# A change to a kernel

A Trainium2 kernel in Tile. Each change is traced through the code before it is run; then its result is given, and at the end why.

## The inputs

From the reference program:

~~~python
D_MODEL = 1024
BATCH = 1
SEQ = 1024
DEPTH = 2
N_MIXERS = 2
N_HEADS = 8
QK_HEAD_DIM = 128
V_HEAD_DIM = 128
KV_RANK = 256
IDX_HEADS = 8
IDX_HEAD_DIM = 64
TOPK_MAX = 256
Q_BLOCK = 128
A_IN = N_HEADS * QK_HEAD_DIM + KV_RANK + IDX_HEADS * IDX_HEAD_DIM + IDX_HEAD_DIM + IDX_HEADS
GMLP_HALF = 2 * D_MODEL
GMLP_GROUPS = 8
GMLP_GROUP_DIM = GMLP_HALF // GMLP_GROUPS
CHUNK = 128
D_FF = -(-8 * D_MODEL // (3 * 256)) * 256
N_MOD = 6
EPS = 1e-6
N_A = (DEPTH + 1) // 2
N_B = DEPTH // 2
kernel_name = 'hybrid_dsa_gmlp_swiglu_adaln'
_drawn_inputs = setup_inputs
def setup_inputs(seed: int = 0) -> dict:
    key = jax.random.key(seed)
    ks = jax.random.split(key, 24)
    f32 = jnp.float32
    nrm = lambda k, shape, s: jax.random.normal(k, shape, f32) * s
    D = D_MODEL
    return {
        'x': nrm(ks[0], (BATCH, SEQ, D), 1.0),
        'c': nrm(ks[1], (BATCH, D), 1.0),
        'mod_w': nrm(ks[2], (DEPTH, D, N_MOD * D), 0.5 * D ** -0.5),
        'mod_b': nrm(ks[3], (DEPTH, N_MOD * D), 0.02),
        'norm_mix_g': 1.0 + nrm(ks[4], (DEPTH, D), 0.02),
        'norm_ffn_g': 1.0 + nrm(ks[5], (DEPTH, D), 0.02),
        'a_w_in': nrm(ks[6], (N_A, D, A_IN), D ** -0.5),
        'a_g_kv': 1.0 + nrm(ks[7], (N_A, KV_RANK), 0.02),
        'a_g_kidx': 1.0 + nrm(ks[8], (N_A, IDX_HEAD_DIM), 0.02),
        'a_b_kidx': nrm(ks[9], (N_A, IDX_HEAD_DIM), 0.02),
        'a_w_uk': nrm(ks[10], (N_A, N_HEADS, QK_HEAD_DIM, KV_RANK), QK_HEAD_DIM ** -0.5),
        'a_w_uv': nrm(ks[11], (N_A, N_HEADS, KV_RANK, V_HEAD_DIM), KV_RANK ** -0.5),
        'a_w_o': nrm(ks[12], (N_A, N_HEADS * V_HEAD_DIM, D), (N_HEADS * V_HEAD_DIM) ** -0.5),
        'b_w_in': nrm(ks[13], (N_B, D, 2 * GMLP_HALF), D ** -0.5),
        'b_ln_g': 1.0 + nrm(ks[14], (N_B, GMLP_HALF), 0.02),
        'b_ln_b': nrm(ks[15], (N_B, GMLP_HALF), 0.02),
        'b_w_s': nrm(ks[16], (N_B, GMLP_GROUPS, CHUNK, CHUNK), 0.5 * CHUNK ** -0.5),
        'b_b_s': 1.0 + nrm(ks[17], (N_B, GMLP_GROUPS, CHUNK), 0.1),
        'b_w_out': nrm(ks[18], (N_B, GMLP_HALF, D), GMLP_HALF ** -0.5),
        'ffn_w_gate': nrm(ks[19], (DEPTH, D, D_FF), D ** -0.5),
        'ffn_w_up': nrm(ks[20], (DEPTH, D, D_FF), D ** -0.5),
        'ffn_w_down': nrm(ks[21], (DEPTH, D_FF, D), D_FF ** -0.5),
        'final_g': 1.0 + nrm(ks[22], (D,), 0.02),
    }
def setup_inputs(seed=0):
    import zlib
    import numpy as np
    out = dict(_drawn_inputs(seed))
    spreads = {}
    factors = {'norm_mix_g': 6.774,
     'norm_ffn_g': 6.822,
     'a_g_kv': 8.0,
     'a_g_kidx': 8.0,
     'a_b_kidx': 8.0,
     'b_ln_g': 47.854,
     'b_ln_b': 47.556,
     'final_g': 8.227,
     'b_b_s': 3.395}
    for name, (base, spread) in spreads.items():
        noise = np.random.default_rng([zlib.crc32(name.encode()), seed]).standard_normal(out[name].shape)
        drawn = base * np.exp(spread * noise) if base else spread * noise
        out[name] = __import__('jax').numpy.asarray(drawn.astype(out[name].dtype))
    for name, factor in factors.items():
        out[name] = (out[name] * factor).astype(out[name].dtype)
    return out
~~~

## The kernel

This version passes the check below. Parts that the changes do not touch are left out, as marked.

~~~python
from contextlib import ExitStack
import concourse.bass as bass
import concourse.tile as tile
from concourse import mybir
from concourse.masks import make_identity
from concourse._compat import with_exitstack
F32 = mybir.dt.float32
F32R = mybir.dt.float32r
BF16 = mybir.dt.bfloat16
I32 = mybir.dt.int32
I16 = mybir.dt.int16
U16 = mybir.dt.uint16
AF = mybir.ActivationFunctionType
ALU = mybir.AluOpType
PSUM = bass.MemoryType.PSUM
DRAM = bass.MemoryType.DRAM
P = 128
D = 1024
T = 1024
KT = 8
CW = 512
NH = 8
NB = 8
TOPK = 256
FT = 22
GE = 16
EPS = 1e-6
NEG = -3.0e38
ATT_SCALE = 128 ** -0.5
IDX_SCALE = (8 ** -0.5) * (64 ** -0.5)
RG = {'w': 2, 'k': 5, 'k0': 2, 'v': 2, 'v0': 3, 'q': 4, 'pT': 5}
TK = (((1, 0), (0, 0)), ((1, 1), (0, 1)))
EV = 0
EVT = {(0, 0): 1, (1, 1): 2, (1, 6): 1}
WOF = 1
OFI = {12: 2, 15: 2, 14: 8}
SEQ = ['i2', 'i3', 'i4', 'p0', 'i5', 'i6', 'i7', 'p1']
FO = ['q0', 'q1', 'w', 'c0', 'c1', 'q2', 'q3', 'q4', 'q5', 'q6', 'q7']
KTS = 4
RATE = {2: 0.5, 3: 0.5, 4: 0.5, 5: 0.5, 6: 0.8, 7: 0.95}
CPP = 1
PASS = ((0, 4), (4, 4))
RB = 1
SEQ0 = ['l', 's14']
PH = 1
PHB = (3, 4, 5, 6, 7)
BEG = ['c', 'x0', 'm0', 'i', 'q0', 'm1', 'x1', 's0', 'a0', 's1', 'q1', 'm2', 'a1', 'b0', 'm3', 'q2', 'b1', 'a2', 'm4', 'm5', 'b2', 'b3', 'q3', 'm6', 'b4', 'm7', 'a5', 'a3', 'b5', 'b6', 'a7', 'a4', 'b7', 'a6']
PED = (0,)
QPA = 2
K1 = 8
QWR = 1
SQPL = ((1, 2),)
PIN = 1
KWF = 0
QF = 1
WL = ()
QL = ()
MDW = 1024
MDA = 1
MDP = [(0, 4), (0, 6), (0, 9), (0, 12), (0, 15)]
FIL = {8: 2, 9: 2, 10: 2, 11: 2, 12: 3, 13: 2, 14: 1, 15: 3, 6: 0, 7: 0}
PAT = ('ssssv', 'ssssv', 'sssvs')
QREV = 0
FILP = 0
LOCK = {(5, 1): 0, (3, 3): 1}
SQO = ((0, 1, 2, 3, 4, 5, 6, 7), (4, 5, 6, 7, 0, 1, 2, 3))
BST = False
FB = (0, 1)
TP = ((0, 1, 2, 3, 4, 5, 6, 7), (3, 7))
FPG = 0
ON_ACT = (2, 3, 4)
HI_ACT = (1, 2, 5)
SCT_L = ()
LO_POOL = (1, 2, 5)
LO2_POOL = (0, 2)
SKEW = 6
YS = (2, 5, 9)
ML = 0
PIECES = [4, 4, 3]
PIECES_G = [4, 4]
FIRST = ['13', '12', '11', '10', 'A0', 'A2', 'A3', 'A1', 'x0', 'x2', 'x3', 'x1', '21', '20', '23', 'p1', '22', 'B1', 'B0', 'B2', 'B3', 'x4', 'x6', 'x5', 'x7']
FIRST_O = ['13', '10', '11', 'A2', 'A3', 'x0', 'x3', 'A1', '12', 'x2', 'A0', 'x1', 'p1', '20', '23', 'B3', '21', 'B1', '22', 'B2', 'B0', 'x5', 'x4', 'x7', 'x6']
AHEAD = {4: [("A", i) for i in range(4)], 5: [("1", i) for i in range(4)], 3: [(w, i) for w in "2B" for i in range(4)]}
GS_P = (1,)
GL_P = (0, 2)
WS_P = (0, 2)
WL_P = (1,)
FM2 = (3,)
FORD = (6, 1, 7)
DGW = 1
SQP = (0, 1, 2)
ZY = ((0, 0, 3), (0, 1, 0), (0, 1))
MXA = ((0, 1, 0), (0, 1, 1), (1, 0, 0), (1, 0, 1), (1, 1, 0), (1, 1, 1))
MIX0 = 8
ZORD = ((4, 2, 3, 1, 5, 7, 6), (4, 2, 3, 1, 6, 5, 7))
ZLD = ({0: ((1, 1), (1, 0)), 1: ((0, 0),), 3: ((0, 1),), 6: ((1, 0),)}, {0: ((1, 1), (1, 0)), 1: ((0, 0),), 4: ((0, 1),)})
MM2 = (3,)
MORD = (6, 1, 7)
PF_F = {3: 12, 2: 12, 7: 12, 6: 8, 5: 2}
PF_G = {4: 4, 2: 4, 7: 4, 1: 4, 3: 2, 6: 12}
VN_DVE = 1
V_MODB, V_NMIX, V_NFFN, V_FIN, V_GKV, V_LNG, V_LNB, V_N = 0, 96, 112, 128, 136, 138, 154, 170
@with_exitstack
def trunk(ctx, tc, xT, c, modT, vec, kgb, w_idx, w_q, w_a, wuk, wuv, wo, wg, wu, wd,
          bwu, bwv, bwo, bws, bbs, outT):
    nc = tc.nc
    PE, DVE, ACT, POOL, SP = nc.tensor, nc.vector, nc.scalar, nc.gpsimd, nc.sync
    cst = ctx.enter_context(tc.tile_pool(name="cst", bufs=1))
    pg = ctx.enter_context(tc.tile_pool(name="pg", bufs=37))
    wrp = ctx.enter_context(tc.tile_pool(name="wrp", bufs=2))
    wsp = ctx.enter_context(tc.tile_pool(name="wsp", bufs=8))
    tmp = ctx.enter_context(tc.tile_pool(name="tmp", bufs=4))
    sm = ctx.enter_context(tc.tile_pool(name="sm", bufs=4))
    psa = ctx.enter_context(tc.tile_pool(name="psa", bufs=4, space=PSUM))
    psb = ctx.enter_context(tc.tile_pool(name="psb", bufs=4, space=PSUM))
    drm = ctx.enter_context(tc.tile_pool(name="drm", bufs=1, space=DRAM))
    def page(name, dt=F32):
        return pg.tile([P, 1024], dt, name=name, tag="pg")
    def t2(name, dt=F32):
        return tmp.tile([P, CW], dt, name=name, tag="t2")
    def pa(name):
        return psa.tile([P, CW], F32, name=name, tag="pa")
    def pb(name):
        return psb.tile([P, CW], F32, name=name, tag="pb")
    def hl(name, full=False):
        t = pg.tile([P, 2, CW], F32R, name=name, tag="pg")
        return (t[:, 0, :], t[:, 1, :], t) if full else (t[:, 0, :], t[:, 1, :])
    def f(ap):
        return ap.bitcast(F32)
    def split_w(src, n, name, pool=None, eng=None, rpool=None, pin=False):
        pl_, tag = pool or (wsp, "ws")
        rp, rtag = rpool or (wrp, "wr")
        r = rp.tile([P, 1024], F32, name=name + "r", tag=rtag)
        d = SP.dma_start(r[:, :n], src)
        if pin:
            tc.keep_in_program_order(d)
        h = pl_.tile([P, 1024], F32R, name=name + "h", tag=tag)
        l = pl_.tile([P, 1024], F32R, name=name + "l", tag=tag)
        ACT.copy(h[:, :n], r[:, :n])
        (eng or DVE).tensor_sub(l[:, :n], r[:, :n], f(h[:, :n]))
        return h, l
    def raw_w(src, n, name, pool=None, pin=False):
        pl_, tag = pool or (wsp, "ws")
        r = pl_.tile([P, 1024], F32, name=name, tag=tag)
        d = SP.dma_start(r[:, :n], src)
        if pin:
            tc.keep_in_program_order(d)
        return r
    def slices(t, n, w=P):
        return [t[:, k * w:(k + 1) * w] for k in range(n)]
    def kslices(hl, n, w=P):
        h, l = hl
        return [(h[:, k * w:(k + 1) * w], l[:, k * w:(k + 1) * w]) for k in range(n)]
    def mm3(ps, st, mv, first, last, run=False):
        sh, sl = st
        mh, ml = mv
        PE.matmul(ps, sh, mh, start=first, stop=False, skip_group_check=run)
        PE.matmul(ps, sh, ml, start=False, stop=False, skip_group_check=run)
        PE.matmul(ps, sl, mh, start=False, stop=last, skip_group_check=run)
    def acc_mm(ps, sts, mvs):
        n = len(sts)
        for i in range(n):
            mm3(ps, sts[i], mvs[i], i == 0, i == n - 1)
    def evac(ps, hi, lo):
        ACT.copy(hi, ps)
        DVE.tensor_sub(lo, ps, f(hi))
    SUM_ENG = {1: POOL, 2: POOL, 5: DVE, 6: POOL, 7: POOL}
    LO_ENG = {1: DVE, 2: DVE, 3: DVE, 4: POOL, 5: DVE, 6: DVE, 7: POOL}
    UA_ENG = POOL
    VL_ENG = POOL
    ident = cst.tile([P, P], F32, name="ident")
    make_identity(nc, ident)
    identr = cst.tile([P, P], F32R, name="identr")
    ACT.copy(identr, ident)
    ones = cst.tile([P, P], F32, name="ones")
    DVE.memset(ones, 1.0)
    V = cst.tile([P, V_N], F32, name="V")
    cact = page("cact")
    eps = cst.tile([P, 1], F32, name="eps")
    POOL.memset(eps, EPS)
    csl = cst.tile([P, KT], F32, name="csl")
# ... lines 182 to 184 left out
    def c_load():
        for i in range(2):
            p = pa("cb_ps")
            for k in range(4):
                PE.matmul(p[:, k * P:(k + 1) * P], csl[:, 4 * i + k:4 * i + k + 1].to_broadcast([P, P]), ident,
                          start=True, stop=True)
            ACT.copy(cact[:, i * CW:(i + 1) * CW], p)
    def sq_table():
        d = sm.tile([P, 1], F32, name="dq")
        ACT.activation(d, eps, AF.Sqrt)
    modv = [cst.tile([P, 48], F32, name=f"modv{l}") for l in range(2)]
    asc = [[cst.tile([P, KT], F32, name=f"asc{l}{s}") for s in range(2)] for l in range(2)]
    def mod_dot(l, j, m=None):
        if m is None:
            m = wrp.tile([P, 1024], F32, name="md", tag="wr")
        SP.dma_start(m, modT[l, j])
        dot = sm.tile([P, 1], F32, name="dot")
# ... lines 202 to 212 left out
        else:
            DVE.scalar_tensor_tensor(m, m, 1.0, cact, op0=ALU.mult, op1=ALU.mult, accum_out=dot)
        DVE.tensor_add(modv[l][:, j:j + 1], dot, V[:, V_MODB + 48 * l + j:V_MODB + 48 * l + j + 1])
    def mod_a(l, s, k):
        gcol = (V_NFFN if s else V_NMIX) + 8 * l + k
        j = 24 * s + 8 + k
        DVE.scalar_tensor_tensor(asc[l][s][:, k:k + 1], modv[l][:, j:j + 1], 1.0, V[:, gcol:gcol + 1],
                                 op0=ALU.add, op1=ALU.mult)
    last_sqrt = [None]
    def rsqrt_small(v, n):
        s = sm.tile([P, 8], F32, name="rs_s")
        last_sqrt[0] = ACT.activation(s[:, :n], v, AF.Sqrt)
        y0 = sm.tile([P, 8], F32, name="rs_y0")
        DVE.reciprocal(y0[:, :n], s[:, :n])
        t = sm.tile([P, 8], F32, name="rs_t")
        DVE.tensor_mul(t[:, :n], y0[:, :n], y0[:, :n])
        DVE.scalar_tensor_tensor(t[:, :n], t[:, :n], -0.5, v, op0=ALU.mult, op1=ALU.mult)
        y = sm.tile([P, 8], F32, name="rs_y")
        DVE.scalar_tensor_tensor(y[:, :n], t[:, :n], 1.5, y0[:, :n], op0=ALU.add, op1=ALU.mult)
        return y
    def rstd_bcast(xs, n_feat, acc=None, sqs=None, mid=None, pp=None, sqp=None, bst=BST, order=range(KT)):
        pp = pp or pb
        st = pp("st")
        if sqp is not None:
            acc, sqs = sqp
            xs = [xs[k] for k in order]
            sqs = [sqs[k % len(sqs)] for k in range(KT)]
        elif acc is None:
            acc = t2("acc")
        for k, x in enumerate(xs):
            if k == 0:
                ACT.activation(acc, x, AF.Square)
            else:
                sq = sqs[k] if sqs else t2("sq")
                ACT.activation(sq, x, AF.Square)
                DVE.tensor_add(acc, acc, sq)
        v = sm.tile([P, 8], F32, name="var")
        for b in range(4):
            pe_st = PE.matmul(st[:, b:b + 1], acc[:, b * P:(b + 1) * P], ones[:, 0:1], start=True, stop=True)
        if mid is not None:
            next(mid)
        DVE.tensor_scalar(v[:, :4], st[:, :4], 1.0 / n_feat, EPS, op0=ALU.mult, op1=ALU.add)
        y = rsqrt_small(v[:, :4], 4)
        rb = pp("rb")
        if bst:
            for b in range(4):
                pe_rb = PE.matmul(rb[:, b * P:(b + 1) * P], y[:, b:b + 1].to_broadcast([P, P]), ident, start=True, stop=True)
            pe_chain[:] = [pe_st, pe_rb]
            return rb
        dg = tmp.tile([P, CW], F32, name="dg", tag="wt", bufs=2) if DGW else t2("dg")
        DVE.tensor_mul(dg.rearrange("p (b t) -> p b t", b=4), ident[:, None, :].to_broadcast([P, 4, P]),
                       y[:, :4, None].to_broadcast([P, 4, P]))
        pe_rb = PE.matmul(rb, ones, dg, start=True, stop=True)
        pe_chain[:] = [pe_st, pe_rb]
        return rb
    sqpg, pe_chain = {}, []
    def sq_get(ch):
        h = [sqpg[c][:, i * CW:(i + 1) * CW] for c in (ch, 2) for i in range(2) if c in sqpg]
        return h[0], [h[1]] + ([h[2 + ch]] if len(h) > 2 else [])
    def norm_k(x, rb, a, sh, k, ch):
        xr = t2("xr")
        DVE.tensor_mul(xr, x, rb)
        h = h_all[k][ch]
        ACT.activation(h, xr, AF.Identity, scale=a[:, k:k + 1], bias=sh[:, k:k + 1])
        return h
    x0 = [page("x0") for _ in range(KT)]
    h_all = [page("h") for _ in range(KT)]
    h_all = [(t[:, :CW], t[:, CW:]) for t in h_all]
    rbs = page("rbs")
    acc0 = page("acc0")
    sq0 = [page("sq0") for _ in range(2)]
    for t in [rbs, acc0, cact] + sq0:
        POOL.memset(t[:, 0:1], 0.0)
    def x_load(ch):
        for k in range(KT):
            SP.dma_start(x0[k][:, ch * CW:(ch + 1) * CW], xT[k, :, ch * CW:(ch + 1) * CW])
    def x_stat(ch):
        cs = slice(ch * CW, ch * CW + CW)
        ps = pb("st")
        acc = acc0[:, cs]
        for k in range(KT):
# ... lines 294 to 299 left out
        v = sm.tile([P, 8], F32, name="var")
        DVE.tensor_scalar(v[:, :4], ps[:, :4], 1.0 / D, EPS, op0=ALU.mult, op1=ALU.add)
        y = rsqrt_small(v[:, :4], 4)
        rb = pa("rb")
        for b in range(4):
            PE.matmul(rb[:, b * P:(b + 1) * P], y[:, b:b + 1].to_broadcast([P, P]), ident, start=True, stop=True)
        ACT.copy(rbs[:, cs], rb)
    dots = []
    def mod_first(k):
# ... lines 309 to 313 left out
        if not dots:
            dots.append(pa("dot_ps"))
        for e, j in enumerate((8 + k, k)):
            m = page("md")
            SP.dma_start(m, modT[0, j])
            d = dots[0][:, 2 * k + e:2 * k + e + 1]
            for i in range(KT):
                PE.matmul(d, m[:, i * P:(i + 1) * P], csl[:, i:i + 1], start=i == 0, stop=i == KT - 1)
            DVE.tensor_add(modv[0][:, j:j + 1], d, V[:, V_MODB + j:V_MODB + j + 1])
        mod_a(0, 0, k)
    wis, wqi = [], [None] * KT
    h0 = [[None] * KT for _ in range(2)]
    with tc.issue_after(silu.ins):
        sq_table()
    for t in BEG:
# ... lines 329 to 336 left out
        elif t[0] in "ab":
            k, ch = int(t[1]), int(t[0] == "b")
            cs = slice(ch * CW, ch * CW + CW)
            h0[ch][k] = norm_k(x0[k][:, cs], rbs[:, cs], asc[0][0], modv[0][:, 0:8], k, ch)
        elif t[0] == "i":
            wis += slices(raw_w(w_idx, 8 * 72, "wi", pool=(pg, "pg")), KT, 72)
# ... lines 343 to 345 left out
    kwp = [psa.tile([P, CW], F32, name="kw_ps", tag="pa") for _ in range(2)]
    qip = {(i, 0): pa("qi_ps") for i in range(QPA)}
    for i in range(4):
        qip[i, 1] = pb("qi_ps")
    Q0 = 256
    def q_in(t, ch):
        return t[:, Q0:] if ch == 0 else t
    def kw_mm(k):
        for ch in range(2):
            PE.matmul(kwp[ch][:72], wis[k], h0[ch][k], start=k == 0, stop=k == KT - 1)
    def qi_mm(i, ch, k):
        n = CW if ch else CW - Q0
        PE.matmul(qip[i, ch][:, :n], wqi[k][i], q_in(h0[ch][k], ch), start=k == 0, stop=k == KT - 1)
# ... lines 359 to 367 left out
    for ch in range(2):
# ... lines 369 to 371 left out
    def q_slot(h, ch):
        if ch == 0:
            return qiA[h // 4][:, (h % 4) * 256:(h % 4 + 1) * 256]
        return qiB[h // 2][:, (h % 2) * CW:(h % 2 + 1) * CW]
    def q_out(i, ch, p):
        n = CW if ch else CW - Q0
        q0, q1 = q_slot(2 * i, ch), q_slot(2 * i + 1, ch)
        ACT.copy(q0[0:64], p[0:64, :n])
        DVE.tensor_sub(q0[64:128], p[0:64, :n], f(q0[0:64]))
        ACT.copy(q1[64:128], p[64:128, :n])
        DVE.tensor_sub(q1[0:64], p[64:128, :n], f(q1[64:128]))
    def q_fin():
        for (i, ch), p in qip.items():
            for k in range(K1, KT):
                qi_mm(i, ch, k)
            q_out(i, ch, p)
        for i in range(QPA, 4):
            p = pa("qi_ps")
            for k in range(KT):
                PE.matmul(p[:, :CW - Q0], wqi[k][i], q_in(h0[0][k], 0), start=k == 0, stop=k == KT - 1)
            q_out(i, 0, p)
    wc = []
    def wc_load():
        wc[:] = [slices(raw_w(w_a[8 + i], 1024, "wc", pin=PIN), KT) for i in range(2)]
    q_d = drm.tile([NH, P, T], F32, name="q_d")
    o_d = drm.tile([NH, P, T], F32, name="o_d")
    k_d = drm.tile([NH, P, 2, 768], F32, name="k_d")
    v_d = drm.tile([NH // 2, P, 2, 1536], F32, name="v_d")
    WQ = {}
    def q_load(h):
        if h < NH:
            WQ[h] = slices(raw_w(w_a[h], 1024, "wq", pin=PIN and h == 0), KT)
    gate = [None]
    def pe_step(p, w, mv, k):
        with (tc.issue_after(gate[0].ins) if gate[0] is not None else ExitStack()):
            PE.matmul(p, w[k], mv[k], start=k == 0, stop=k == KT - 1)
    def q_proj(h):
        w = WQ[h]
        q = wsp.tile([P, 1024], F32, name="qT", tag="ws")
        for ch in range(2):
            p = pb("q_ps")
            for k in range(KT):
                pe_step(p, w, h0[ch], k)
# ... lines 415 to 423 left out
    def ckv_chunk(ch):
        cs = slice(ch * CW, ch * CW + CW)
        craw = page("cr").rearrange("p (a t) -> p a t", a=2)
        for i in range(2):
            p = pb("c_ps")
            for k in range(KT):
                pe_step(p, wc[i], h0[ch], k)
# ... lines 431 to 434 left out
        ACT.copy(craw[:, 1, :], p)
        rb = rstd_bcast([craw[:, i, :] for i in range(2)], 256, pp=pa if CPP else pb, bst=True)
        for i in range(2):
            cr = craw[:, i, :]
            DVE.scalar_tensor_tensor(cr, cr, V[:, V_GKV + i:V_GKV + i + 1], rb, op0=ALU.mult, op1=ALU.mult)
            ACT.copy(ckv[i][0][:, cs], cr)
            POOL.tensor_sub(ckv[i][1][:, cs], cr, f(ckv[i][0][:, cs]))
        yield
    mod_q = [(0, j) for j in range(16, 48)] + [(1, j) for j in range(48)]
    def filler(n=3, pages=False):
        for _ in range(n):
            if mod_q:
                mod_dot(*mod_q.pop(0), page("md") if pages else None)
    def mod_need(l, j):
        while mod_q and mod_q[0] < (l, j):
            filler(1)
    def side():
        for t in FO:
            if t == "w":
                wc_load()
            elif t[0] == "f":
                filler(int(t[1:]), FPG)
            else:
                yield from (ckv_chunk if t[0] == "c" else q_proj)(int(t[1]))
    side_work = side()
    credit = [0.0]
    def pump(c, g=None):
        credit[0] += c
        gate[0] = g
        while credit[0] >= 1:
            credit[0] -= 1
            next(side_work, None)
        gate[0] = None
    def emit(seq):
        for t in seq:
            if t == "l":
                q_load(0)
            elif t[0] == "s":
                pump(int(t[1:]))
            elif t[0] == "i":
                idx_scores(int(t[1]))
            elif t[0] == "p":
                for _ in topk_prep(groups[int(t[1])]):
                    pass
# ... lines 479 to 483 left out
    for ch in range(2):
        p = pa("kn_ps")
        for b in range(4):
            PE.transpose(p[:, b * 72:(b + 1) * 72], kw[:72, (ch * 4 + b) * P:(ch * 4 + b + 1) * P], ident[:72, :72])
# ... lines 488 to 490 left out
    mv = cst.tile([P, NB, 2], F32, name="mv")
    for b in range(NB):
        st6 = sm.tile([P, 6], F32, name="st6")
        DVE.bn_stats(st6, kn[:, b, 0:64])
        DVE.bn_aggr(mv[:, b, :], st6)
    kv_ = sm.tile([P, NB], F32, name="kvar")
# ... lines 497 to 506 left out
    aw = cst.tile([P, NB, 8], F32, name="aw")
    sg = cst.tile([P, NB, 8], F32, name="sg")
# ... lines 509 to 512 left out
    for ch in range(2):
        p = pa("kT_ps")
        for b in range(4):
            kt_ = PE.transpose(p[:, b * P:(b + 1) * P], kdup[:, (ch * 4 + b) * P:(ch * 4 + b + 1) * P], ident)
# ... lines 517 to 535 left out
    for qbs in ((3, 2, 1, 0), (5, 4), (7, 6)):
        t = pg.tile([P, 2048], BF16, name="bias", tag="pg")
# ... lines 538 to 551 left out
    PADD = POOL
    def idx_scores(qb):
        n = (qb + 1) * P
        s_ = sc[qb]
        for s0 in range(0, n, CW):
# ... lines 557 to 559 left out
            e = t2("se")[:, :w] if np_ else None
            order = list(range(8 - np_))
            for i in range(np_):
                order.insert(2 * i, 8 - np_ + i)
            first = {0: True, 1: True}
            for h in order:
                p = pa("lg_ps")
                c0 = (qb - 4) * P if qb >= 4 else (qb - 2) * P
                q = q_slot(h, qb // 4)[:, c0:c0 + P]
                PE.matmul(p[:, :w], q, kiH[:, s0:s0 + w], start=True, stop=False)
                lg_ = PE.matmul(p[:, :w], q, kiL[:, s0:s0 + w], start=False, stop=True)
                pump(RATE[qb] * w / CW, lg_)
                on = h >= 8 - np_
# ... lines 573 to 576 left out
                if first[on]:
                    if on:
                        POOL.tensor_scalar(o, r[:, :w], g, None, op0=ALU.mult)
                    else:
                        DVE.tensor_scalar(o, r[:, :w], g, 0.0, op0=ALU.mult, op1=ALU.add)
                    first[on] = False
                elif on:
                    POOL.tensor_scalar(r[:, :w], r[:, :w], g, None, op0=ALU.mult)
# ... lines 585 to 590 left out
    er = tmp.tile([P, 1024], BF16, name="er", tag="wt", bufs=2).rearrange("p (o n) -> p o n", o=1)
    names = ("cnt", "sgn", "need", "thr", "hikey", "lokey", "mul", "off")
    R_ = {}
    G_ = {}
    for g in groups:
        G_[g] = {n: cst.tile([P, 3], F32, name=f"{n}{g[0]}") for n in names}
        for q, i in enumerate(g):
            R_[i] = {n: t[:, q:q + 1] for n, t in G_[g].items()}
    def mask_diag(qb, fill):
        dgn = sc[qb][:, qb * P:(qb + 1) * P]
        POOL.affine_select(out=dgn, in_=dgn, compare_op=ALU.is_ge, fill=fill, base=0,
                           pattern=[[-1, P]], channel_multiplier=1)
    def views(i):
        qb = blocks[i]
        n = (qb + 1) * P
        ne = wide.get(qb, n)
        hk = bias[qb].bitcast(I16)
        lo = sc[qb].bitcast(U16).rearrange("p (n u) -> p n u", u=2)[:, :, 0]
        hi = sc[qb].bitcast(I16).rearrange("p (n u) -> p n u", u=2)[:, :, 1]
        half = pages[qb].bitcast(U16)
        return n, hk, lo, hi, half[:, :n], half[:, ne:ne + n]
    def search(g, keys, res):
        G = G_[g]
# ... lines 614 to 645 left out
    def topk_high(g):
        DVE.memset(G_[g]["thr"], -0.5)
        yield from search(g, lambda i: keys_[blocks[i]], "hikey")
    def topk_low(g):
        G = G_[g]
# ... lines 651 to 683 left out
    def chain(st_):
        for w, g in st_:
            yield from (topk_high if w else topk_low)(groups[g])
# ... lines 687 to 690 left out
    def ring(name, n):
        if name not in rings:
            rings[name] = [[pg.tile([P, 2, CW], F32R, name="rg" + name, tag="pg") for _ in range(n)], 0]
        r = rings[name]
        t = r[0][r[1] % n]
        r[1] += 1
        return t[:, 0, :], t[:, 1, :], t
    def split_pg(src, n, name, eng=None):
        r = wrp.tile([P, 1024], F32, name=name + "r", tag="wr")
        SP.dma_start(r[:, :n], src)
        h, l, _ = ring("w", RG["w"])
        ACT.copy(h[:, :n], r[:, :n])
        (eng or POOL).tensor_sub(l[:, :n], r[:, :n], f(h[:, :n]))
        return h, l
    K, VV = {}, {}
    def flat(t):
        return t.rearrange("p a t -> p (a t)")
    def evac_pool(p, hi, lo, mode):
        w = p.shape[-1]
        r = t2("er")
        ACT.copy(r[:, :w], p)
        if mode == 1:
            ACT.copy(hi, p)
        else:
            POOL.tensor_copy(hi, r[:, :w])
        POOL.tensor_sub(lo, r[:, :w], f(hi))
    def evac2(p, hi, lo):
        evac_pool(p, hi, lo, EV) if EV else evac(p, hi, lo)
    def prep(h, ps_):
# ... lines 720 to 730 left out
        if ps_ == 2:
            POOL.dma_start(kt[:, :, :o], k_d[h, :, :, CW:CW + o])
        p = pa("k_ps")
        acc_mm(p[:, :tw], wk, [(a[:, cs], b[:, cs]) for a, b in ckv])
        evac2(p[:, :tw], kh[:, o:o + tw], kl[:, o:o + tw])
# ... lines 736 to 739 left out
        if h % 2 == 0:
# ... lines 741 to 751 left out
            for b2 in range(nq // 2):
                p = pa("v_ps")
                for s in range(2):
                    b = qb0 + 2 * b2 + s
# ... lines 756 to 769 left out
    def scores(ps_, q, KK, Sp):
        qb0, nq = PASS[ps_]
        qh, ql = q
        den = sm.tile([P, 4], F32, name="den")
# ... lines 774 to 776 left out
        for qs in (range(nq - 1, -1, -1) if QREV and ps_ else range(nq)):
            qb = qb0 + qs
            n = (qb + 1) * P
            if n > CW or qs in (0, 3):
                S = wsp.tile([P, 1024], F32, name="S", tag="ws")
# ... lines 782 to 784 left out
            S_ = S[:, off:off + n]
            Sq[qs] = S_
            nm = sm.tile([P, 4], F32, name="nm")
            for ci, s0 in enumerate(range(0, n, CW)):
                w_ = min(CW, n - s0)
                kh, kl = KK[ci]
                p = pa("s_ps")
                mm3(p[:, :w_], (qh[:, qs * P:(qs + 1) * P], ql[:, qs * P:(qs + 1) * P]),
                    (kh[:, :w_], kl[:, :w_]), True, True)
# ... lines 794 to 800 left out
    def values(h, ps_, VT, Sp):
# ... lines 802 to 806 left out
        rd = sm.tile([P, 4], F32, name="rd")
        DVE.reciprocal(rd[:, :nq], den[:, :nq])
        rdh, rdl = [sm.tile([P, 4], F32R, name=n) for n in ("rdh", "rdl")]
        DVE.tensor_copy(rdh[:, :nq], rd[:, :nq])
        DVE.tensor_sub(rdl[:, :nq], rd[:, :nq], f(rdh[:, :nq]))
        if not RB:
            dg = tmp.tile([P, CW], F32, name="dgo", tag="wt", bufs=2)
            POOL.tensor_mul(dg[:, :tw].rearrange("p (b t) -> p b t", b=nq), ident[:, None, :].to_broadcast([P, nq, P]),
                            rd[:, :nq, None].to_broadcast([P, nq, P]))
        po = pa("o_ps")
        for sg in range(0, nsb, per):
            p = pb("pt_ps")
            ph, pl, _ = ring("pT", RG["pT"])
            rg = []
            for j in range(per):
# ... lines 822 to 826 left out
                rg.append((j * tw + q0 * P, (j + 1) * tw))
            cp = [(0, CW)] if per == 2 and rg[1][0] == tw else rg
            for c0, c1 in cp:
                md = EVT.get((ps_, sg))
# ... lines 831 to 837 left out
                vo = (sb % 4) * 256 + (h % 2) * P
                vh, vl = VT[sb // 4]
                mm3(po[:, c0 - j * tw:tw], (vh[:, vo:vo + P], vl[:, vo:vo + P]),
                    (ph[:, c0:c1], pl[:, c0:c1]), sb == 0, sb == nsb - 1)
            yield
        rb = pb("rdb")
        if RB:
            for b in range(nq):
                for i, r in enumerate((rdh, rdl)):
                    PE.matmul(rb[:, b * P:(b + 1) * P], r[:, b:b + 1].to_broadcast([P, P]), identr,
                              start=i == 0, stop=i == 1)
        else:
            PE.matmul(rb[:, :tw], ones, dg[:, :tw], start=True, stop=True)
        o = t2("o")
        ACT.copy(o[:, :tw], po[:, :tw])
        DVE.tensor_mul(o[:, :tw], o[:, :tw], rb[:, :tw])
        SP.dma_start(o_d[h, :, qb0 * P:qb0 * P + tw], o[:, :tw])
    x1 = [None] * KT
    def residual(ps, xk, ch, gate, src=None):
        cs = slice(ch * CW, ch * CW + CW)
        DVE.scalar_tensor_tensor(xk[:, cs], ps, gate, (xk[:, cs] if src is None else src), op0=ALU.mult, op1=ALU.add)
    g_d = drm.tile([FT, P, T], F32, name="g_d")
    def mv_new():
        return {j: [] for j in range(1, 8)}
    def part(raw, op, other, eng, eng2):
        hi, lo = hl("mv")
        if op is None:
            s = raw
        else:
            s = t2("ms")
            eng.tensor_tensor(s, raw, other, op=op)
        ACT.copy(hi, s)
        eng2.tensor_sub(lo, s, f(hi))
        return hi, lo
    def norm_raw(x, rb, a, sh, k, h):
        xr = t2("xr")
        DVE.tensor_mul(xr, x, rb)
        ACT.activation(h, xr, AF.Identity, scale=a[:, k:k + 1], bias=sh[:, k:k + 1])
    def moving(xp, ch, a, sh, B, mid=None, pp=None, m2=(), order=(1, 6, 7)):
        cs = slice(ch * CW, ch * CW + CW)
        rb = rstd_bcast([x[:, cs] for x in xp], D, mid=mid, pp=pp, sqp=sq_get(ch), order=SQO[ch])
        for k in range(4):
            for i in range(2):
                q = (2 * i + ch, k // 2)
                if k % 2 == 0:
                    B[q] = page("hq")
                r = B[q][:, (k % 2) * CW:(k % 2 + 1) * CW]
                B[2 * i + ch, "abcd", k] = r
                norm_raw(xp[k + 4 * i][:, cs], rb, a, sh, k + 4 * i, r)
            a_, b_, c_, d_ = [B.get((j, "abcd", k)) for j in range(4)]
            if ch == 0:
                B[2].append(part(a_, None, None, None, POOL if k % 2 else DVE))
                B[4].append(part(c_, ALU.subtract, a_, POOL, POOL if k % 2 else DVE))
            else:
                B[3].append(part(b_, ALU.subtract, d_, DVE, DVE))
                B[5].append(part(d_, None, None, None, POOL))
            if mid is not None and k in m2:
                next(mid)
        if ch:
            for j in order:
                x, y = {1: (0, 3), 6: (0, 1), 7: (2, 3)}[j]
                for k in range(4):
                    B[j].append(part(B[x, "abcd", k], ALU.add, B[y, "abcd", k],
                                     POOL if k == 1 else DVE, POOL if k % 2 else DVE))
    x_d = [drm.tile([KT, P, T], F32, name="x_d") for _ in range(2)]
    def x_save(x, ch):
        cs = slice(ch * CW, ch * CW + CW)
        for k in range(KT):
            SP.dma_start(x_d[0][k, :, cs], x[k][:, cs])
    def out_win(src, wsrc, gate, x, pieces, xsrc=None, first=None, hook=None):
        starts = [2 * sum(pieces[:i]) for i in range(len(pieces))]
        raw = {}
        def load(pi, what, i):
            n, s = pieces[pi], starts[pi]
            t = page("wraw" if what in "AB" else "graw")
            raw[pi, what, i] = t
            if what in "12":
                for c0 in range(0, T, T if xsrc is None else CW):
                    c1 = c0 + (T if xsrc is None else CW)
                    SP.dma_start(t[:, c0:c1], src[s + i + (n if what == "2" else 0)][:, c0:c1])
            else:
                for h, (mo, ko) in enumerate(((0, 0), (4, n)) if what == "A" else ((0, n), (4, 0))):
                    SP.dma_start(t[:, h * CW:h * CW + n * P], wsrc(i + mo, s + ko, n))
        todo = [t for t in (first or FIRST) if t[0] not in "12" or int(t[1]) < pieces[0]]
        pre = {}
        def x_get(m):
            x[m] = page("x1")
            SP.dma_start(x[m], (x_d[0] if xsrc is None else xsrc)[m])
        def prep(pi, j):
            if pi < len(pieces) and (pi, j) not in pre:
                pre[pi, j] = (mv_prep(pi, j), w_prep(pi, j))
        def fetch(n):
            for _ in range(n):
                if todo:
                    t = todo.pop(0)
                    if t[0] == "x":
                        if t[1] == "0":
                            x[:] = [None] * KT
                        x_get(int(t[1]))
                    elif t[0] == "p":
                        prep(0, int(t[1]))
                    else:
                        load(0, t[0], int(t[1]))
        def eng(tab, i):
            return POOL if i in tab else DVE
        def halves(pi, what, i, n=CW):
            t = raw.get((pi, what, i))
            return (t[:, :n], t[:, CW:CW + n]) if t is not None else (None, None)
        def split(t, s, n, e):
            ACT.copy(t[:, 0, :n], s)
            e.tensor_sub(t[:, 1, :n], s, f(t[:, 0, :n]))
            return t[:, 0], t[:, 1]
        def mv_prep(pi, j):
            n = pieces[pi]
            r = []
            for i in range(n):
# ... lines 954 to 961 left out
                t = pg.tile([P, 2, CW], F32R, name="gm", tag="pg")
# ... lines 963 to 966 left out
        def w_prep(pi, j):
            n = pieces[pi] * P
            r = []
            for m in range(4):
                (a11, a22), (a12, a21) = halves(pi, "A", m, n), halves(pi, "B", m, n)
                s = {1: a11, 2: a12, 7: a11, 4: a22, 5: a21, 3: a12}.get(j)
                if j == 6:
                    eng(WS_P, m).tensor_sub(a11, a11, a21)
                    s = tmp.tile([P, CW], F32, name="wsum", tag="wt", bufs=2)[:, :n]
                    eng(WS_P, m).tensor_sub(s, a22, a11)
                t = wsp.tile([P, 2, CW], F32R, name="wst", tag="ws")
                h, l = split(t, s, n, eng(WL_P, m))
                if j == 6:
                    eng(WS_P, m).tensor_sub(a12, a12, s)
                    eng(WS_P, m).tensor_add(a21, a21, a22)
                r.append([(h[:, k * P:(k + 1) * P], l[:, k * P:(k + 1) * P]) for k in range(pieces[pi])])
            return r
        ORD = (1, 2, 6, 7, 4, 5, 3)
        DST = {1: (0, 0), 2: (0, 0), 6: (0, 1), 7: (4, 1), 4: (4, 0), 5: (4, 1), 3: (0, 1)}
        def run():
            fetch(len(todo))
            for pi, n in enumerate(pieces):
                last = pi == len(pieces) - 1
                if last:
                    for q in SQP:
                        sqpg[q] = page("sqp")
                        POOL.memset(sqpg[q][:, 0:1], 0.0)
                X = [pa("d_ps") for _ in range(4)]
                Z = None
                for o, j in enumerate(ORD):
                    prep(pi, j)
                    if o < 6:
                        prep(pi, ORD[o + 1])
                    if last and o == 4:
                        prep(pi, 3)
                    if not last:
                        for what, i in AHEAD.get(j, ()):
                            if what in "AB" or i < pieces[pi + 1]:
                                load(pi + 1, what, i)
                        if j == 3:
                            prep(pi + 1, 1)
                    if j in (2, 5):
                        Z = [pb("d_ps") for _ in range(4)]
                    mv, w = pre[pi, j]
                    mo, ch = DST[j]
                    for m in range(4):
                        p = (X if j in (1, 6, 7, 4) else Z)[m]
                        with (tc.issue_after(pe_chain[LOCK[j, m]].ins) if last and (j, m) in LOCK else ExitStack()):
                            for k in range(n):
                                mm3(p, w[m][k], mv[k], k == 0 and j in (1, 2, 5), k == n - 1 and j in (2, 3, 4), j != 2)
                        residual(p, x[m + mo], ch, gate[:, m + mo:m + mo + 1])
                    if hook is not None:
                        hook()
                    if last and j == 4:
                        yield 0
            yield 1
        return fetch, run()
    fetch_o, W0 = out_win(o_d, lambda m, i0, n: wo[m, :, i0 * P:(i0 + n) * P], modv[0][:, 16:24], x1, [4], xT,
                          FIRST_O, lambda: filler(WOF, True))
    units = [(h, ps_) for ps_ in range(len(PASS)) for h in range(NH)]
    pre_ = {0: prep(*units[0])}
    Sps, VTs = {}, {}
    def steps(g, n):
        for _ in range(n):
            next(g, None)
    for u in range(len(units) + 1):
        if u + 1 < len(units):
            pre_[u + 1] = prep(*units[u + 1])
        sg_ = vg_ = None
        if u < len(units):
            Sps[u] = []
            q, KK, VTs[u] = pre_.pop(u)
            sg_ = scores(units[u][1], q, KK, Sps[u])
        if u:
            vg_ = values(*units[u - 1], VTs.pop(u - 1), Sps.pop(u - 1))
        for t in PAT[min(u // 8, 2) if u != 8 else 2]:
            if t == "v" and vg_ is not None:
                steps(vg_, 1)
            if t == "s" and sg_ is not None:
                steps(sg_, 1)
        if vg_ is not None:
            steps(vg_, 10)
        if u < len(units):
            filler(FIL.get(u, 0), FILP)
            fetch_o(OFI.get(u, 0))
    def combo(r, j, H=CW):
# ... lines 1053 to 1055 left out
        t = wsp.tile([P, 2, H], F32R, name="wst", tag="ws")
        if o[1] is None:
            s = o[0]
        else:
            s = tmp.tile([P, H], F32, name="wsum", tag="wt", bufs=2)
# ... lines 1061 to 1064 left out
    def ffn(l, x, B, pieces, filler):
        H = CW
        def load(i):
            r = []
            for src in (wg, wu):
                t = wrp.tile([P, 1024], F32, name="wgu", tag="wr")
                SP.dma_start(t, src[l, i])
                r += [t[:, :H], t[:, H:]]
            return r
        fetch, down = out_win(g_d, lambda m, i0, n: wd[l, m, :, i0 * P:(i0 + n) * P], modv[l][:, 40:48], x, pieces)
        def prod(ps, r, j, i):
            w = r[j] if isinstance(r, dict) else combo(r, j)
            for k in range(4):
                sh, sl = w[k]
                mh, ml = B[j][k]
                PE.matmul(ps, sh, mh, start=k == 0, stop=False)
                PE.matmul(ps, sh, ml, start=False, stop=False)
                PE.matmul(ps, sl, mh, start=False, stop=k == 3)
            if i == FT - 1:
                fetch(PF_F.get(j, 0))
        def early(i, r, X):
            p4, p2 = pa("p4"), pa("p2")
            if i < SKEW:
                for _ in range(YS.count(2 * i)):
                    yield None
            prod(p4, r, 4, i)
            ACT.copy(X[:, :CW], p4)
            if i < SKEW:
                for _ in range(YS.count(2 * i + 1)):
                    yield None
            prod(p2, r, 2, i)
# ... lines 1096 to 1098 left out
        def mid(i, r, X):
            p3 = pb("p3")
            prod(p3, r, 3, i)
            p5 = pb("p5")
            prod(p5, r, 5, i)
            if X is None:
                X = page("uv")
                for _ in early(i, r, X):
                    pass
            Y = page("gu")
# ... lines 1109 to 1116 left out
        def fin(i, r):
            X, Y = Xs.pop(i), Ys.pop(i)
            v, u, gB, uA = X[:, :CW], X[:, CW:], Y[:, :CW], Y[:, CW:]
            p1 = pb("p1")
            prod(p1, r, 1, i)
            DVE.tensor_add(u, u, p1)
            DVE.tensor_add(v, v, p1)
            p6 = pa("p6")
            prod(p6, r, 6, i)
            DVE.tensor_add(u, u, p6)
            DVE.tensor_mul(u, u, gB)
            SP.dma_start(g_d[i, :, CW:], u)
            p7 = pb("p7")
            prod(p7, r, 7, i)
            DVE.tensor_add(v, v, p7)
# ... lines 1132 to 1136 left out
        def pre(i):
            r = load(i)
            es[i] = {4: combo(r, 4), 2: combo(r, 2)}
        for i in range(min(3, SKEW)):
            pre(i)
        for i in range(SKEW):
            if i >= 3:
                pre(i)
            es[i] = yield from early(i, es[i], pgs[i])
        for _ in range(YS.count(2 * SKEW)):
            yield None
        for i in range(ML):
            mid(i, load(i), es[i] if i < SKEW else None)
        for i in range(FT):
            r = load(i)
            if i >= ML:
                mid(i, r, es[i] if i < SKEW else None)
            fin(i, r)
            filler()
# ... lines 1156 to 1158 left out
    for ch in W0:
# ... lines 1160 to 1163 left out
        if ch:
            F0 = ffn(0, x1, M0, PIECES, lambda: filler(3, True))
            next(F0)
        moving(x1, ch, asc[0][1], modv[0][:, 24:32], M0, F0 if ch else None, pa, FM2, FORD)
        x_save(x1, ch)
    z_d = drm.tile([NB, P, 2 * D], F32, name="z_d")
    y_d = drm.tile([GE, P, T], F32, name="y_d")
    def gmlp(x, B, pieces):
        st = cst.tile([P, NB, 4, 6], F32, name="zst")
        Q = {3: ((0, 0),), 4: ((1, 1),), 5: ((0, 0), (0, 1)), 2: ((1, 0), (1, 1)), 1: ((0, 0), (1, 1)),
             6: ((1, 0), (0, 0)), 7: ((0, 1), (1, 1))}
        def zload(pr, q, pool, tag):
            ts = []
            for k2 in range(2):
                t = pool.tile([P, 1024], F32, name="wzr", tag=tag)
                SP.dma_start(t, bwv[2 * pr + q[0], 2 * q[1] + k2])
                ts.append(t)
            return [ts[k // 2][:, (k % 2) * CW:(k % 2 + 1) * CW] for k in range(4)]
        def zcombo(raw, j, k):
            t = wsp.tile([P, 2, CW], F32R, name="wz", tag="ws")
            s = raw[Q[j][0]][k]
            if len(Q[j]) > 1:
                s2 = tmp.tile([P, CW], F32, name="wsum", tag="wt", bufs=2)
                SUM_ENG[j].tensor_tensor(s2, s, raw[Q[j][1]][k], op=ALU.subtract if j > 5 else ALU.add)
                s = s2
            ACT.copy(t[:, 0], s)
            LO_ENG[j].tensor_sub(t[:, 1], s, f(t[:, 0]))
            return t[:, 0], t[:, 1]
        def finish(z, b, fc):
            ACT.activation(z, z, AF.Gelu)
            DVE.bn_stats(st[:, b, fc, :], z)
            SP.dma_start(z_d[b, :, fc * CW:(fc + 1) * CW], z)
        def halves(n):
            pp = [page(n) for _ in range(2)]
            return [pp[i // 2][:, (i % 2) * CW:(i % 2 + 1) * CW] for i in range(4)]
        for pr in range(2):
            raw = {}
            v = u = g = None
            for n, j in enumerate(ZORD[pr]):
# ... lines 1203 to 1208 left out
                if j == 3:
                    g = halves("zg")
                ps = [(pb if n % 2 else pa)("z_ps") for _ in range(4)]
                for k in range(4):
                    w = zcombo(raw, j, k)
                    for bb in range(4):
                        sh, sl = B[j][k]
                        o = bb * P
                        mm3(ps[bb], (sh[:, o:o + P], sl[:, o:o + P]), w, k == 0, k == 3)
                    if (pr, n, k) in ZY:
                        yield None
                for bb, p in enumerate(ps):
# ... lines 1221 to 1230 left out
                    for t, o, js, b, fc in ((u[bb] if u else None, ALU.add, (6, 1), bb + 4, 2 * pr + 1),
# ... lines 1232 to 1234 left out
                        if j in js:
                            DVE.tensor_tensor(t, t, p, op=o)
                            need = {0: (1, 4, 5, 7), 1: (3, 5), 3: (1, 2, 3, 6)}[(b // 4) + 2 * (fc % 2)]
                            if all(q in ZORD[pr][:n + 1] for q in need):
                                finish(t, b, fc)
                if (pr, n) in ZY:
                    yield None
        zmv = cst.tile([P, NB, 2], F32, name="zmv")
        for b in range(NB):
            DVE.bn_aggr(zmv[:, b, :], st[:, b].rearrange("p a s -> p (a s)"))
        zv = sm.tile([P, NB], F32, name="zvar")
        DVE.tensor_scalar(zv, zmv[:, :, 1], EPS, None, op0=ALU.add)
        zr_ = rsqrt_small(zv, NB)
        zr = cst.tile([P, NB], F32, name="zr")
        DVE.tensor_copy(zr, zr_)
        zb = cst.tile([P, NB], F32, name="zb")
        DVE.scalar_tensor_tensor(zb, zmv[:, :, 0], -1.0, zr, op0=ALU.mult, op1=ALU.mult)
        def mix_w(g):
            ws3 = wsp.tile([P, 8, P], F32, name="ws3", tag="ws")
# ... lines 1254 to 1259 left out
            DVE.tensor_sub(wc[:, 0:P], ws3[:, 0, :], f(wc[:, P:2 * P]))
            p = pa("rw_ps")
            PE.matmul(p[:, :P], ones, ws3[:, 0, :], start=True, stop=True)
            for e in range(2):
# ... lines 1264 to 1267 left out
        def mix_v(g, i):
            zg = wsp.tile([P, 1024], F32, name="zg", tag="ws")
# ... lines 1270 to 1286 left out
        mw, vn = {}, {}
        fetch, down = out_win(y_d, lambda m, i0, n: bwo[m, :, i0 * P:(i0 + n) * P], modv[1][:, 16:24], x, pieces)
        def prepare(g, what):
            if g < 8:
                if what == 2:
                    mw[g] = mix_w(g)
                else:
                    vn[g, what] = mix_v(g, what)
        for g in range(8):
            r = []
            for e in range(2):
                t = wrp.tile([P, 1024], F32, name="wgu", tag="wr")
                SP.dma_start(t, bwu[2 * g + e])
                r += [t[:, :CW], t[:, CW:]]
            def prod(ps, j):
                w = combo(r, j)
                for k in range(4):
                    mm3(ps, w[k], B[j][k], k == 0, k == 3)
                if g == 7:
                    fetch(PF_G.get(j, 0))
            p3 = pb("p3")
            prod(p3, 3)
            p5 = pb("p5")
            prod(p5, 5)
            if g == 1:
                late_out()
            X = page("uv")
            p4 = pa("p4")
            prod(p4, 4)
            v, u = X[:, :CW], X[:, CW:]
            ACT.copy(v, p4)
            p2 = pa("p2")
            prod(p2, 2)
            ACT.copy(u, p2)
            Y = page("gu")
# ... lines 1322 to 1327 left out
            def gate_out(t, e, ch, g=g):
                gate_fin(t, e, ch, gate_mix(e, ch, g), g)
            def gate_mix(e, ch, g):
# ... lines 1331 to 1335 left out
                for b2 in range(2):
                    pm = (pa if (e, ch, b2) in MXA else pb)("mx_ps")
                    for b in range(2):
                        o = (2 * b2 + b) * 256 + e * P
                        q = pm[:, b * 256:(b + 1) * 256]
                        PE.matmul(q, vh_[:, o:o + P], wc[:, 0:256], start=True, stop=False)
                        PE.matmul(q, vl_[:, o:o + P], wc[:, P:P + 256], start=False, stop=True)
                    pv = pm.rearrange("p (b a t) -> p b a t", b=2, a=2)
                    yv = y[:, b2 * 256:(b2 + 1) * 256].rearrange("p (b t) -> p b t", b=2)
# ... lines 1345 to 1348 left out
            def gate_fin(t, e, ch, y, g):
                j = 2 * g + e
                ACT.activation(t, t, AF.Gelu)
                DVE.tensor_mul(t, t, y)
                SP.dma_start(y_d[j, :, ch * CW:(ch + 1) * CW], t)
            p1 = pb("p1")
            prod(p1, 1)
            if g:
# ... lines 1357 to 1359 left out
            DVE.tensor_add(v, v, p1)
            p6 = pb("p6")
            prod(p6, 6)
            DVE.tensor_add(u, u, p6)
            if g:
                gate_out(u, 1, 1)
                prepare(g + 1, 1)
                prepare(g + 1, 2)
            if g >= MIX0:
                y00 = gate_mix(0, 0, g)
            p7 = pb("p7")
            prod(p7, 7)
            DVE.tensor_add(v, v, p7)
            if g == 0:
                prepare(0, 1)
                prepare(0, 2)
                prepare(0, 0)
            if g:
                gate_fin(v, 0, 0, y00 if g >= MIX0 else gate_mix(0, 0, g), g)
                prepare(g + 1, 0)
            else:
                def late_out(gate_out=gate_out, gB=gB, uA=uA, u=u, v=v):
                    gate_out(gB, 0, 1)
                    gate_out(u, 1, 1)
                    prepare(1, 1)
                    prepare(1, 2)
                    gate_out(uA, 1, 0)
                    gate_out(v, 0, 0)
                    prepare(1, 0)
        yield from down
    M1 = mv_new()
    for ch in F0:
        if ch is None:
            continue
        if ch == 0:
            mod_need(2, 0)
            for s in range(2):
                for k in range(KT):
                    mod_a(1, s, k)
        if ch:
            G = gmlp(x1, M1, PIECES_G)
            next(G)
        moving(x1, ch, asc[1][0], modv[1][:, 0:8], M1, G if ch else None, pa, MM2, MORD)
        x_save(x1, ch)
    M2 = mv_new()
    for ch in G:
        if ch is None:
            continue
        if ch:
            F1 = ffn(1, x1, M2, PIECES, lambda: None)
            next(F1)
        moving(x1, ch, asc[1][1], modv[1][:, 24:32], M2, F1 if ch else None, pa, FM2, FORD)
        x_save(x1, ch)
    for ch in F1:
        if ch is None:
            continue
        cs = slice(ch * CW, ch * CW + CW)
        rb = rstd_bcast([x[:, cs] for x in x1], D, sqp=sq_get(ch), order=SQO[ch], pp=pa, bst=FB[ch])
        rs = None
        if TP[ch]:
            rs = page("rs")[:, :CW]
            ACT.copy(rs, rb)
        for k in range(KT):
            o = page("o")[:, :CW]
            x, fg = x1[k][:, cs], V[:, V_FIN + k:V_FIN + k + 1]
            if k in TP[ch]:
                POOL.tensor_mul(o, x, rs)
                ACT.activation(o, o, AF.Identity, scale=fg)
            else:
                DVE.scalar_tensor_tensor(o, x, fg, rb, op0=ALU.mult, op1=ALU.mult)
            SP.dma_start(outT[k, :, cs], o)
def _layout(i):
    import numpy as np
    def ca(a):
        return np.ascontiguousarray(a)
    def wt(w, width=128):
        k, m = w.shape
        return ca(w.reshape(k // 128, 128, m // width, width).transpose(2, 1, 0, 3)).reshape(m // width, 128, -1)
    def cols(v):
        return ca(np.reshape(v, (-1, 128)).T)
    i = {k: np.asarray(v) for k, v in i.items()}
# ... lines 1441 to 1470 left out
def kernel(**inputs):
# ... lines 1472 to 1474 left out
    arrays = _layout(inputs)
    nc = bacc.Bacc("TRN2", target_bir_lowering=False, num_devices=1)
    args = [nc.dram_tensor(n, a.shape, mybir.dt.from_np(a.dtype), kind="ExternalInput").ap()
            for n, a in arrays.items()]
    args.append(nc.dram_tensor("outT", (8, 128, 1024), F32, kind="ExternalOutput").ap())
    with tile.TileContext(nc, schedule_with_timeline_sim=True) as tc:
        trunk(tc, *args)
    r = run_bass_kernel_spmd(nc, [arrays], core_ids=[0])
# ... lines 1483 to 1485 left out
~~~

## The check

Each version is built for the chip and then run in the instruction-level simulator with its race detector on. The run must end, and the outputs must be finite and agree with the reference within bounds. A version can fail by a data race, a semaphore race, a deadlock, NaN or inf, wrong values, a read of memory that it has not written, or a refusal by the build. The simulator fills memory that was never written with NaN and refuses most reads of bytes that still belong to an earlier tile. Tile gives a tile its slot at its first write; tiles of one tag take their slots in the order in which the code first writes them, while other ready work may be reordered; a deadlock over slots is found when the kernel is built.

## Change 1, to the kernel above

~~~diff
--- before.py
+++ after.py
@@ -62,7 +62,7 @@
 PAT = ('ssssv', 'ssssv', 'sssvs')
 QREV = 0
 FILP = 0
-LOCK = {(5, 1): 0, (3, 3): 1}
+LOCK = {3: {(5, 1): 0, (5, 3): 1}, 4: {(5, 1): 0, (5, 2): 1}}
 SQO = ((0, 1, 2, 3, 4, 5, 6, 7), (4, 5, 6, 7, 0, 1, 2, 3))
 BST = False
 FB = (0, 1)
@@ -74,7 +74,7 @@
 LO_POOL = (1, 2, 5)
 LO2_POOL = (0, 2)
 SKEW = 6
-YS = (2, 5, 9)
+YS = (2, 3, 9)
 ML = 0
 PIECES = [4, 4, 3]
 PIECES_G = [4, 4]
@@ -89,7 +89,7 @@
 FORD = (6, 1, 7)
 DGW = 1
 SQP = (0, 1, 2)
-ZY = ((0, 0, 3), (0, 1, 0), (0, 1))
+ZY = ((0, 0, 2), (0, 0, 3), (0, 1))
 MXA = ((0, 1, 0), (0, 1, 1), (1, 0, 0), (1, 0, 1), (1, 1, 0), (1, 1, 1))
 MIX0 = 8
 ZORD = ((4, 2, 3, 1, 5, 7, 6), (4, 2, 3, 1, 6, 5, 7))
@@ -873,9 +873,13 @@
         xr = t2("xr")
         DVE.tensor_mul(xr, x, rb)
         ACT.activation(h, xr, AF.Identity, scale=a[:, k:k + 1], bias=sh[:, k:k + 1])
-    def moving(xp, ch, a, sh, B, mid=None, pp=None, m2=(), order=(1, 6, 7)):
+    def moving(xp, ch, a, sh, B, mid=None, pp=None, m2=(), order=(1, 6, 7), out=False):
         cs = slice(ch * CW, ch * CW + CW)
         rb = rstd_bcast([x[:, cs] for x in xp], D, mid=mid, pp=pp, sqp=sq_get(ch), order=SQO[ch])
+        if out:
+            rbs = page("rbs")[:, :CW]
+            ACT.copy(rbs, rb)
+            rb = rbs
         for k in range(4):
             for i in range(2):
                 q = (2 * i + ch, k // 2)
@@ -1011,7 +1015,7 @@
                     mo, ch = DST[j]
                     for m in range(4):
                         p = (X if j in (1, 6, 7, 4) else Z)[m]
-                        with (tc.issue_after(pe_chain[LOCK[j, m]].ins) if last and (j, m) in LOCK else ExitStack()):
+                        with (tc.issue_after(pe_chain[LOCK[n][j, m]].ins) if last and (j, m) in LOCK[n] else ExitStack()):
                             for k in range(n):
                                 mm3(p, w[m][k], mv[k], k == 0 and j in (1, 2, 5), k == n - 1 and j in (2, 3, 4), j != 2)
                         residual(p, x[m + mo], ch, gate[:, m + mo:m + mo + 1])
@@ -1399,7 +1403,7 @@
         if ch:
             G = gmlp(x1, M1, PIECES_G)
             next(G)
-        moving(x1, ch, asc[1][0], modv[1][:, 0:8], M1, G if ch else None, pa, MM2, MORD)
+        moving(x1, ch, asc[1][0], modv[1][:, 0:8], M1, G if ch else None, pb if ch else pa, MM2, MORD, ch == 1)
         x_save(x1, ch)
     M2 = mv_new()
     for ch in G:
~~~

### Trace

1. The hunks, in order.
   - `LOCK` becomes a dict keyed by piece size, 3 or 4. It names PE matmul groups of `j` = 5 only; (3, 3) is gone.
   - `YS` goes from (2, 5, 9) to (2, 3, 9). It sets the yield points of `ffn`, around the tag "pa" tiles `p4` and `p2`.
   - `ZY` goes from ((0,0,3),(0,1,0),(0,1)) to ((0,0,2),(0,0,3),(0,1)). It sets the yield points of `gmlp`, around `z_ps` in "pa" and "pb".
   - `moving` gains `out`. When set, a "pg" page `rbs` takes a ScalarE copy of PSUM `rb` and replaces it.
   - `out_win` reads `LOCK[n][j, m]`.
   - The `gmlp` call of `moving` uses `pb` for ch 1, with `out` true there.

2. Key lookup. The expression is `... if last and (j, m) in LOCK[n] else ExitStack()`. The condition runs first, and `last` short-circuits, so `LOCK[n]` is indexed only on the last piece. The last sizes are `[4]` for `W0`, 3 for `PIECES = [4, 4, 3]` and 4 for `PIECES_G = [4, 4]`. Both keys exist, so there is no KeyError, and `n` is the `enumerate(pieces)` value at that point.

3. Is `pe_chain` filled and fresh at `j` = 5? `ORD` is (1, 2, 6, 7, 4, 5, 3), and `if last and j == 4: yield 0` sits at o = 4. The consumer then runs `moving(x1, 0, ...)` or, for `F1`, `rstd_bcast` directly; both end with `pe_chain[:] = [pe_st, pe_rb]`. The generator resumes afterwards at o = 5. Both entries are this stage's ch 0 instructions, traced before any `j` = 5 matmul.

4. Can the earlier lock close a cycle? For size 3, group (5,1) follows `pe_st` and (5,3) follows `pe_rb`; for size 4 the latter moves to (5,2).
   - `pe_rb` needs `acc`, `st`, the DVE/ACT rsqrt chain, `dg` and a "pa" slot. The "pa" slots belonged to `X`, whose last use is `j` = 4; its readers are the `residual` calls of that `j`, already traced.
   - `dg` takes tag "wt", last used by `wsum` of `j` = 6, also earlier.
   - `prep(pi, 3)` is called at o = 4, before the yield, so operands of `j` = 3 do not enter the chain.
   - Nothing `pe_rb` needs comes from `j` = 5 or 3, so every edge points forward. `j` = 5 takes a new `Z` of four "pb" tiles, whose earlier holders are the `j` = 2 tiles, read by traced residuals. Dropping (3, 3) removes only a NoSync ordering edge; (5, m) precedes (3, 3) anyway, and data dependencies remain Tile's.

5. `YS` by hand.
   - `early(i)` yields `YS.count(2 * i)` times before `prod(p4...)` and `YS.count(2 * i + 1)` times before `prod(p2...)`. The old points were i=1 start, i=2 middle, i=4 middle. The new ones are i=1 start, i=1 middle, i=4 middle.
   - There are three `None` yields both times. The consumer takes one by `next(F0)`, one by `next(mid)` in `rstd_bcast`, and one by `if mid is not None and k in m2` with `FM2 = (3,)`. The counts match, so the later 0 and 1 yields reach the `for` loops as before.

6. "pa" order in `ffn` for ch 1: `p4(0)`, `p2(0)`, `st`, `p4(1)`, `rb`, `p2(1)`, `p4(2)`, and so on.
   - Handles for `p4(1)` and `p2(1)` exist before `st`, but a slot is taken only at the first write, so `st` is third.
   - `p4(1)` is read by `ACT.copy(X[:, :CW], p4)` before the yield. `rb` is fifth; its slot is `p4(0)`'s, read already. `p2(1)` takes a sixth slot after `p2(0)`'s evacuation, inside omitted lines 1096 to 1098 of `early`, which precede the next `early`. `rb` lasts through `norm_raw` for k = 3, before the third resume.
   - The weight tiles `es[0..2]` are six "ws" tiles of 8, made by `pre` before the first yield; moving the second yield makes none earlier.

7. `ZY` by hand. `next(G)` runs pr 0, n 0 (`j` = 4, "pa") for k = 0, 1, 2 and stops. `next(mid)` in `rstd_bcast` runs k = 3 and stops at (0,0,3). The resume after k = 3 of `moving` evacuates n 0, runs n 1 (`j` = 2, "pb") and stops at (0,1). Again there are three yields. `B[4]` and `B[2]` are filled entirely by `moving` on ch 0, so both products have their `B` operands before ch 1 adds any.

8. Do the unfinished `z_ps` accumulations starve the statistics? Four "pa" tiles stay open across `rstd_bcast`, and their evacuation is now emitted after the whole k loop of `moving`. With `pp=pa`, `st` would wait on that evacuation. The call passes `pb if ch else pa`, so ch 1 takes `st` and `rb` from "pb". Prior "pb" holders are the four `Z` tiles of `j` = 5 and 3, read by traced residuals. The next "pb" writers, four `z_ps` of n 1, need `st` (read by `tensor_scalar`) and `rb` (read by `ACT.copy(rbs, rb)`) gone, and both readers come earlier. Program order alone satisfies every slot. Two live PSUM tiles have separate banks, so the `start=True` of `pe_st` does not clear `z_ps` bits: the Trainium skill limits that clearing to the output's own bank.

9. Operands of the copy. `ACT.copy(rbs, rb)` is fp32 PSUM to fp32 SBUF, [128, 512], legal for ScalarE. `norm_raw` then does `DVE.tensor_mul(xr, x, rb)` with two SBUF inputs, both from partition 0, so their quadrants agree. Only `[:, :CW]` of the page is written, and that is all that is read. The name `rbs` is local to `moving`, which never uses the outer `rbs`.

10. The additional page, tag "pg", 37 slots. When `rbs` is first written, holders that can outlive it are x (8), `hq` of ch 0 (4), `B[2]` and `B[4]` (8), plus `wzr` pages if lines 1203 to 1208 use "pg" (4 for the two quadrants of `ZLD[0][0]`): 24, and 25 with `rbs`. The `sqp` pages end at `pe_st`.
    - k = 0 adds 2 `hq`, one `B[3]`, one `B[5]`: 29. k = 1 adds 2, k = 2 adds 4, k = 3 adds 2: 35 even if no x page is freed.
    - `rbs` ends with the last `norm_raw`, before `B[6]`, `B[1]`, `B[7]` are asked for. The set of pages from there on is the same as before. The `z` evacuation pages now come after `B[3]` and `B[5]` instead of before, which lowers the load during the loop.
    - SBUF size is unchanged, since the pool's 37 slots are fixed.

11. Correction to step 10: x pages end only with `x_save`, emitted after `moving`. That also held before, and those DMAs read x that is final by then, so they are ready work needing no page. After `rbs` is freed the later demand on them is unchanged in total.

12. Values. `rbs` equals `rb` exactly in fp32. `ZY`, `YS` and `LOCK` alter order only, with the start and stop of each accumulation group as before.

13. Forecast. No certain fault emerged. The riskiest new access is `st`/`rb` in "pb" while four `z_ps` stay open in "pa"; `pb if ch else pa` together with `ACT.copy(rbs, rb)` closes it. The remaining doubt is page-slot order around omitted lines 1203 to 1230. A pass is expected, with a slot deadlock the likeliest alternative.

Verdict before the run: it passes the check (chance of passing: 86 in 100).

### Result

The version passed the check. It also gave the right result on a Trainium2 chip.

## Why change 1 passed

A near version deadlocked:

~~~text
DeadlockException: Deadlock detected!
Tile wzr_11650 (needed by I-11651, InstDMACopy from kernel.py::1179) is waiting for a slot of tag 'wr' of pool 'wrp' (bufs=2); all of that tag's slots are held by wzr_10877, wzr_10879.
Tile st_10936 (needed by I-10953, InstMatmult from kernel.py::251) is waiting for a slot of tag 'pa' of pool 'psa' (bufs=4); all of that tag's slots are held by z_ps_10887, z_ps_10888, z_ps_10889, z_ps_10890.
If the tiles on a line above must be live at the same time, raise bufs= for their tag or give some of them another tag.
  line 1480, in kernel: with tile.TileContext(nc, schedule_with_timeline_sim=True) as tc:
~~~

From that version to this one:

~~~diff
--- before.py
+++ after.py
@@ -63,5 +63,5 @@
 QREV = 0
 FILP = 0
-LOCK = {(5, 1): 0, (3, 3): 1}
+LOCK = {3: {(5, 1): 0, (5, 3): 1}, 4: {(5, 1): 0, (5, 2): 1}}
 SQO = ((0, 1, 2, 3, 4, 5, 6, 7), (4, 5, 6, 7, 0, 1, 2, 3))
 BST = False
@@ -75,5 +75,5 @@
 LO2_POOL = (0, 2)
 SKEW = 6
-YS = (2, 5, 9)
+YS = (2, 3, 9)
 ML = 0
 PIECES = [4, 4, 3]
@@ -874,7 +874,11 @@
         DVE.tensor_mul(xr, x, rb)
         ACT.activation(h, xr, AF.Identity, scale=a[:, k:k + 1], bias=sh[:, k:k + 1])
-    def moving(xp, ch, a, sh, B, mid=None, pp=None, m2=(), order=(1, 6, 7)):
+    def moving(xp, ch, a, sh, B, mid=None, pp=None, m2=(), order=(1, 6, 7), out=False):
         cs = slice(ch * CW, ch * CW + CW)
         rb = rstd_bcast([x[:, cs] for x in xp], D, mid=mid, pp=pp, sqp=sq_get(ch), order=SQO[ch])
+        if out:
+            rbs = page("rbs")[:, :CW]
+            ACT.copy(rbs, rb)
+            rb = rbs
         for k in range(4):
             for i in range(2):
@@ -1012,5 +1016,5 @@
                     for m in range(4):
                         p = (X if j in (1, 6, 7, 4) else Z)[m]
-                        with (tc.issue_after(pe_chain[LOCK[j, m]].ins) if last and (j, m) in LOCK else ExitStack()):
+                        with (tc.issue_after(pe_chain[LOCK[n][j, m]].ins) if last and (j, m) in LOCK[n] else ExitStack()):
                             for k in range(n):
                                 mm3(p, w[m][k], mv[k], k == 0 and j in (1, 2, 5), k == n - 1 and j in (2, 3, 4), j != 2)
@@ -1400,5 +1404,5 @@
             G = gmlp(x1, M1, PIECES_G)
             next(G)
-        moving(x1, ch, asc[1][0], modv[1][:, 0:8], M1, G if ch else None, pa, MM2, MORD)
+        moving(x1, ch, asc[1][0], modv[1][:, 0:8], M1, G if ch else None, pb if ch else pa, MM2, MORD, ch == 1)
         x_save(x1, ch)
     M2 = mv_new()
~~~

The place where it could most easily have broken is ch 1 of the `gmlp` call of `moving`. `next(G)` has opened four "pa" `z_ps` groups with k = 0 to 2, and `next(mid)` adds k = 3 and stops at (0, 0, 3). Their evacuation is traced only at the later resume, after the k = 3 pass of `moving`, which itself needs `rb`. The changed call takes `st` and `rb` from "pb" (`pb if ch else pa`), so neither waits for a `z_ps` slot. `ACT.copy(rbs, rb)` then frees the "pb" bank early, and `norm_raw` reads the page.

The near version lacks that, keeping `pa`. Its message names the starved tile: `st_10936` waits for tag "pa", all four slots "held by z_ps_10887, z_ps_10888, z_ps_10889, z_ps_10890". `psa` has bufs=4, so `st` as a fifth tile cannot start until a `z_ps` is read, and the readers are traced after the k loop of `moving`, which needs `rb` and so `st`. The `wzr` line on tag 'wr' is likely a consequence, its holders waiting on the stalled work.

The rule is that a tile waits until its tag has a free slot, and readers that are themselves held up behind the waiter's result cannot free one; it comes from the message and the code. Being traced later is not enough by itself: the kernel before the change also traces the evacuation of four open "pa" `z_ps` after the first write of `st`, at `next(mid)`, but ahead of `rb` and the pages of the loop, and it passes. In the near version the evacuation is likely held by its pages, which are first written after the loop's pages of tag "pg"; the evacuation lines are left out. The near version also has the old `LOCK` and `YS`; the message names neither.

The trace in hindsight. Step 8 decided it: it named the four open "pa" tiles, the starving of `st` under `pp=pa`, and the "pb" choice that avoids it, which is what the near run's message shows. One total was false: step 10's additions of 4, 2, 4 and 2 to 25 pages give 37, not 35, which is all 37 slots with none to spare, if four `wzr` pages are in "pg" as it supposes; the message shows two `wzr` tiles in tag 'wr'. Recounted: old `YS` yields at i = 1 start, i = 2 middle, i = 4 middle, new at i = 1 start, i = 1 middle, i = 4 middle; three `ZY` yields; pages 25, 29, 31, 35, then 37. Steps 6, 10 and 13 leaned on left-out lines of `early` and `gmlp`; the pass settles the doubt about page slots for the build.

To carry over. When a yield point moves so that accumulators stay open across another stage, count the open PSUM tiles against the bufs of the tag which that stage draws from, and check that their readers do not wait, for data or for a slot of a tile they write, on what that stage produces.
